# A change to a kernel

A Trainium2 kernel in raw Bass. Each change is traced through the code before it is run; then its result is given, and at the end why.

## The inputs

From the reference program:

~~~python
D_MODEL = 2048
BATCH = 1
SEQ = 256
DEPTH = 1
DEC_BATCH = 8
DEC_SEQ = 1
PAST_LEN = 2048
PAGE_SIZE = 128
F32 = jnp.float32
HEAD_DIM = 128
RET_HEADS = D_MODEL // (2 * HEAD_DIM)
NSA_HEADS = D_MODEL // (2 * HEAD_DIM)
NSA_KV_HEADS = 2
RET_W = RET_HEADS * HEAD_DIM
NSA_W = NSA_HEADS * HEAD_DIM
KV_W = NSA_KV_HEADS * HEAD_DIM
MIX_W = RET_W + NSA_W
RET_CHUNK = 128
RET_ROPE_THETA = 10000.0
ROPE_THETA = 500000.0
ROT_DIM = HEAD_DIM // 4
CMP_BLOCK = 64
SEL_TOPK = 16
WINDOW = 512
WIN_Q_BLOCK = 128
SEL_Q_BLOCK = 64
N_GROUPS = 4
EXPERTS_PER_GROUP = 8
N_EXPERTS = N_GROUPS * EXPERTS_PER_GROUP
EXPERT_TOPK = 2
D_EXPERT = 512
MOE_BLOCK = 128
LN_EPS = 1e-5
GN_EPS = 1e-5
NEG = -1e30
DEEPNORM_ALPHA = (2 * DEPTH) ** 0.25
DEEPNORM_BETA = (8 * DEPTH) ** -0.25
SPLITS = (RET_W, RET_W, RET_W, RET_W, NSA_W, KV_W, KV_W, KV_W, KV_W, KV_W, KV_W, NSA_HEADS * 3)
IN_W = sum(SPLITS)
kernel_name = 'retnet_nsa_hymba_hmoe_deepnorm_step'
~~~

The reference program's inputs, by name, type and shape:

~~~text
x_prompt: float32 [1, 256, 2048]
x_sample: float32 [8, 1, 2048]
cache_cmp_k: float32 [1, 160, 128, 2, 128]
cache_cmp_v: float32 [1, 160, 128, 2, 128]
cache_sel_k: float32 [1, 160, 128, 2, 128]
cache_sel_v: float32 [1, 160, 128, 2, 128]
cache_win_k: float32 [1, 8, 512, 2, 128]
cache_win_v: float32 [1, 8, 512, 2, 128]
state_ret: float32 [1, 8, 8, 128, 128]
page_table: int32 [8, 16]
w_in: float32 [1, 2048, 6680]
w_cmp_k: float32 [1, 64, 128]
w_cmp_v: float32 [1, 64, 128]
ret_gn_g: float32 [1, 1024]
w_o: float32 [1, 2048, 2048]
ln1_g: float32 [1, 2048]
ln1_b: float32 [1, 2048]
w_group: float32 [1, 2048, 4]
b_group: float32 [1, 4]
w_expert: float32 [1, 2048, 32]
b_expert: float32 [1, 32]
w_gate: float32 [1, 32, 2048, 512]
w_up: float32 [1, 32, 2048, 512]
w_down: float32 [1, 32, 512, 2048]
ln2_g: float32 [1, 2048]
ln2_b: float32 [1, 2048]
~~~

## The kernel

This version passes the check below. Parts that the changes do not touch are left out, as marked.

~~~python
from contextlib import ExitStack
import numpy as np
import concourse.bass as bass
from concourse import mybir
F32 = mybir.dt.float32
I32 = mybir.dt.int32
ALU = mybir.AluOpType
F32R = mybir.dt.float32r
ACT = mybir.ActivationFunctionType
AX_X = mybir.AxisListType.X
P = 128
D = 2048
KT = D // P
NP_TOK, NS_TOK = 256, 8
T = NP_TOK + NS_TOK
TOK = ((0, 128), (128, 128), (256, 8))
DH = 128
H = 8
# ... lines 19 to 24 left out
CHUNK = 512
# ... lines 26 to 31 left out
BS = 32
NOVER = 2 * T // BS
N_FIRST, WIDE_AT = 2, (9, 16)
N_WIDE = len(WIDE_AT)
NB = NE + N_WIDE
POSITION = tuple(e for e in range(NE) for _ in range(1 + (e in WIDE_AT)))
FIRST_BLOCK = tuple(POSITION.index(e) for e in range(NE))
BY_RANK = WIDE_AT + tuple(e for e in range(N_FIRST, NE) if e not in WIDE_AT) + tuple(range(N_FIRST))
# ... lines 40 to 46 stand in the diff
SCALE = DH ** -0.5
ALPHA = 2.0 ** 0.25
NEG = -1e30
EPS = 1e-5
RET_SCALE = DH ** -0.5
def _rope_table(pos, rot, theta):
# ... lines 53 to 55 left out
def _layout(parts):
    at, places = 0, {}
    for name, a in parts:
# ... lines 59 to 61 left out
    for name, a in parts:
        table[:a.shape[0], places[name][0]:places[name][0] + a.shape[1]] = a
    return table, places
def constants():
# ... lines 66 to 78 left out
    prompt = [
        ("ident", np.eye(P)), ("dmask", dmask), ("causal", causal),
# ... lines 81 to 86 left out
        ("eps", np.full((P, 1), EPS)),
# ... lines 88 to 90 left out
    router = [
        ("ident", np.eye(P)), ("eps", np.full((P, 1), EPS)),
# ... lines 93 to 109 left out
    sample = [
        ("own", eye8), ("own_add", (eye8 - 1.0) * -NEG),
# ... lines 112 to 116 left out
        ("earlier", np.tile((b33[None] < b33[:, None]).reshape(1, -1) * 1.0, (16, 1))),
# ... lines 118 to 129 left out
    def link(self, ins):
        ins.then_inc(self.sem, 1)
        self.k += 1
        self.eng.wait_ge(self.sem, self.value())
# ... lines 134 to 158 left out
SLOT = 4 * CHUNK
NSLOT = 17
# ... lines 161 to 169 left out
FRONT_SLOTS = 3
# ... lines 171 to 181 left out
def phase_f(nc, block, a, o, m, sem):
    arena, ps, ft, cst = m.arena, m.ps, m.xt, m.cst
    _, CP = constants()[0]
    c_ = lambda n, r=P: cst[0:r, CP[n][0]:CP[n][0] + CP[n][1]]
    ident = c_("ident")
    take = Taker(arena, 0, KVC)
    ring = take(FRONT_SLOTS, KT, 2 * DH)
# ... lines 189 to 209 left out
    stats, agg, rstd = take(2, 2, 6), take(2, 2, 2), take(2, 2)
# ... lines 211 to 219 left out
    S = {n: sem(n) for n in names.split()}
# ... lines 221 to 234 left out
    def _(sp):
        for pair, col in enumerate(GROUP_COLS):
# ... lines 237 to 240 left out
            if pair == 0:
                for part in range(4):
                    k4 = slice(4 * part, 4 * part + 4)
                    sp.dma_start(x[:, k4, :], a["x_t"].rearrange("p (k t) -> p k t", k=KT)[:, k4, :]).then_inc(loaded[part], 16)
                    sp.dma_start(ring[:, 0, k4, :], w_in[:, k4, col:col + 2 * DH]).then_inc(loaded[part], 16)
                continue
            for part in (0, 1):
                k8 = slice(8 * part, 8 * part + 8)
                sp.dma_start(ring[:, pair % FRONT_SLOTS, k8, :], w_in[:, k8, col:col + 2 * DH]).then_inc(w_full[pair % FRONT_SLOTS][part], 16)
# ... lines 250 to 255 left out
    def _(pool):
        pool.memset(zero, 0.0).then_inc(S["zero_ready"], 1)
        pool.memset(w_gl, 0.0).then_inc(S["zero_ready"], 1)
        for g in (0, 1):
            src = a["page_table"][4 * g:4 * g + 4, :].rearrange("s n -> (s n)").unsqueeze(1).unsqueeze(2)
            pool.dma_start(page_of[:, g:g + 1], src.broadcast_to([64, 2, 1])).then_inc(S["rows_in"], 16)
# ... lines 262 to 295 left out
        pool.tensor_copy(m.runs.rearrange("p d (h f) -> p d h f", h=H),
                         ident.rearrange("p (f d) -> p d f", d=ND).unsqueeze(2).broadcast_to([P, ND, H, P // ND])).then_inc(S["s_spread"], 1)
# ... lines 298 to 305 left out
    def _(act):
        A = nc.scalar
# ... lines 308 to 311 left out
        def tok_out(p):
            act.wait_ge(S["k_tok"], p + 1)
            A.copy(tok[:, p], ps[:, 2 + p % 2, :].rearrange("p (t c) -> p t c", t=2)).then_inc(S["tok_in"], 1)
# ... lines 315 to 318 left out
        def take_tile(n):
            act.wait_ge(S["tile_done"], n + 1)
            bank = ps[:, n % 2, 0:T]
            if n < 4:
                A.copy(kt[:, n // 2, n % 2], bank).then_inc(S["a_free"], 1)
            elif n < 6:
                A.copy(ck_t[:, n % 2], bank).then_inc(S["a_free"], 1)
            elif n < Q_TILE:
# ... lines 327 to 329 left out
                A.copy(v_t[:, n % 2], bank[:, 0:NP_TOK]).then_inc(S["a_free"], 1)
            elif n < R_TILE:
# ... lines 332 to 334 left out
                A.copy(q_t[:, i % 3], bank).then_inc(S["a_free"], 1)
            else:
                r, j = (n - R_TILE) // 8, (n - R_TILE) % 8
                h = 2 * r + j % 2
                if j in (4, 5):
# ... lines 340 to 342 left out
                    A.copy(rv_t[:, j % 2], bank[:, 0:NP_TOK]).then_inc(S["a_free"], 1)
                elif j in (6, 7):
# ... lines 345 to 347 left out
                    A.activation(rg_t[:, j % 2], bank[:, 0:NP_TOK], ACT.Silu).then_inc(S["a_free"], 1)
# ... lines 349 to 357 left out
        def retained(h):
# ... lines 359 to 361 left out
            A.activation(k_dec[:, u], ps[:, 2 + u, 256:512].rearrange("p (t d) -> p t d", t=2), ACT.Copy,
                         scale=c_("k_dec")[:, h:h + 1]).then_inc(S["r_kv"], 1)
        for n in range(N_TILES + 3):
            if n == 2:
                act.wait_ge(S["gl_in"], 16)
                act.wait_ge(S["zero_ready"], 2)
                A.copy(w_gl[:, :, 0:NGL], gl_packed.rearrange("p (k n) -> p k n", k=KT)).then_inc(S["gl_wide"], 1)
# ... lines 369 to 376 left out
            if n in (14, 20):
                out, src = (("s_wk", "win_k"), ("s_wv", "win_v"))[n // 20]
                dst = o[out].rearrange("a s t k d -> (a s) t (k d)")
                act.dma_start(dst[:, 0:WIN - 1, :], a[src][:, 1:WIN, :]).then_inc(S["win_moved"], 16)
            if n == 10:
                act.wait_ge(S["c4_ready"], 1)
                A.copy(kc4, ps[:, 4, 0:8].rearrange("p (k b) -> p k b", k=KV))
                A.copy(vc4[0:4, :], ps[0:4, 4, 256:512]).then_inc(S["c4_in"], 1)
            if n == 12:
                act.wait_ge(S["gl_done"], 1)
                A.copy(gl_sb, ps[:, 4, 0:T]).then_inc(S["gl_ev"], 1)
# ... lines 388 to 397 left out
            if Q_TILE + 3 <= n < R_TILE + 3:
                act.wait_ge(S["n_pt"], n - Q_TILE - 2)
                A.copy(prob_t[:, 0:512], ps[:, 4, :]).then_inc(S["a_pt"], 1)
# ... lines 401 to 409 left out
            if Q_TILE + 3 <= n < R_TILE + 3:
                i = n - Q_TILE - 3
                act.wait_ge(S["n_o"], i + 1)
                A.copy(ft[:, H + i, 0:NP_TOK], ps[:, 7, 0:NP_TOK]).then_inc(S["n_out"], 1)
            if n >= R_TILE + 6:
                r, j = (n - R_TILE) // 8, (n - R_TILE) % 8
                if j in (6, 7):
                    h = 2 * r + j - 6
                    act.wait_ge(S["r_var"], h + 1)
                    A.activation(rstd[:, h % 2], agg[:, h % 2, :, 1], ACT.Sqrt, bias=c_("eps")).then_inc(S["r_std"], 1)
        act.wait_ge(S["s_rows"], 1)
        A.copy(rows[0:64, 0:2, :], ps[0:64, 2, 128:384].rearrange("p (g d) -> p g d", g=2))
        A.copy(rows[0:32, 2, :], ps[0:32, 2, 384:512]).then_inc(S["s_rows_in"], 1)
        act.wait_ge(S["gate_out"], 16)
    @block.vector
    def _(v):
        done = m.dve = Counter(v, m.dve_done)
# ... lines 427 to 435 left out
        def rope_full(n):
# ... lines 437 to 441 left out
            bank = ps[:, n % 2, 0:T]
# ... lines 443 to 445 left out
            v.sem_inc(S["v_free"], 1)
            v.tensor_tensor(by_head(G_RK if is_k else G_RQ)[:, h], r_tmp[0][:, NP_TOK:T], r_tmp[1][:, NP_TOK:T], ALU.add)
            done.link(v.tensor_tensor(out[:, 0:NP_TOK], r_tmp[0][:, 0:NP_TOK], r_tmp[1][:, 0:NP_TOK], ALU.add))
            v.sem_inc(S["r_k" if is_k else "r_q"], 1)
# ... lines 450 to 462 left out
        def shares(i):
# ... lines 464 to 475 left out
            v.sem_inc(S["n_prob"], 1)
# ... lines 477 to 485 left out
        def normed(h):
            u = h % 2
            v.wait_ge(S["r_o"], h + 1)
            bank = ps[:, 4 + u]
# ... lines 490 to 500 left out
            v.tensor_scalar(o_n[:, u, 1], o1[:, u], agg[:, u, 1, 0:1], rstd[:, u, 1:2], ALU.subtract, ALU.mult).then_inc(S["r_on"], 1)
# ... lines 502 to 517 left out
        def pool_sum(u):
# ... lines 519 to 523 left out
            v.sem_inc(S["gath_free"], 1)
            if g:
                v.sem_inc(S["wsl_free"], 1)
# ... lines 527 to 589 left out
        v.sem_inc(S["pooled"], 1)
    @block.tensor
    def _(pe):
        def half(n, part):
# ... lines 594 to 599 left out
            cols = slice(n % 2 * DH, n % 2 * DH + DH)
# ... lines 601 to 725 left out
        def sample_rows():
# ... lines 727 to 730 left out
            pe.transpose(ps[0:32, 2, 3 * P:4 * P], s_t[:, G_KVW, 0:32], ident).then_inc(S["s_rows"], 1)
# ... lines 732 to 793 left out
def phase_s(nc, block, a, o, m, sem):
    arena, ps, xt, ident, tr = m.arena, m.ps, m.xt, m.cst[:, 0:P], m.s_t
# ... lines 796 to 830 left out
    S = {n: sem(n) for n in names.split()}
# ... lines 832 to 916 left out
    def _(act):
        A = nc.scalar
        def exps(h):
            act.wait_ge(S["s_nm"], h + 1)
            A.activation(prob[:, h, :], prob[:, h, :], ACT.Exp, bias=nm[:, h, 0:1], accum_out=sums[:, h, 0:1])
            A.activation(probw[:, h, :], probw[:, h, :], ACT.Exp, bias=nm[:, h, 1:2], accum_out=sums[:, h, 1:2]).then_inc(S["s_exp"], 1)
        def turned_probs(h):
            act.wait_ge(S["s_pt"], h + 1)
            A.copy(pt[:, h], ps[:, h, :].rearrange("p (j r) -> p j r", j=4)).then_inc(S["s_pt_a"], 1)
        def keep_out(q):
            act.wait_ge(S["s_vst"], 2 * q + 2)
            A.copy(outs[:, 2 * q:2 * q + 2, :], ps[:, 4 + q, :].rearrange("p (b d) -> p b d", b=2)).then_inc(S["s_out_a"], 1)
        for i in range(2 * NS_TOK):
            if i >= 2:
                act.wait_ge(S["s_scored"], i - 1)
            for c in range(5):
                n = 5 * i + c
                act.wait_ge(S["s_turned"], n + 1)
                A.copy(keys_t[:, i % 2, c], ps[:, 5 + n % 3, :]).then_inc(S["s_keys"], 1)
            if i == 1:
                act.wait_ge(S["s_kct"], 1)
                A.copy(kct.rearrange("p a b -> p (a b)"), ps[:, 3, :]).then_inc(S["s_kct_in"], 1)
            if i == 1:
                act.wait_ge(S["s_v"], 1)
                A.copy(v_row[:, 0:4].rearrange("p s e -> p (s e)"), ps[:, 4, :]).then_inc(S["s_v_in"], 1)
                A.copy(v_row[:, 4:8].rearrange("p s e -> p (s e)"), ps[:, 1, :]).then_inc(S["s_v_in"], 1)
            if i == 2:
                act.wait_ge(S["s_cmax"], 1)
                A.activation(prob_c[0:64, :], prob_c[0:64, :], ACT.Exp, bias=cn[0:64], accum_out=csum[0:64]).then_inc(S["s_cexp"], 1)
# ... lines 946 to 953 left out
        A.activation(std[0:64, :], agg[0:64, 1:2], ACT.Sqrt, bias=m.cst[0:64, CP["eps"][0]:CP["eps"][0] + 1]).then_inc(S["s_std"], 1)
        keep_out(2)
        act.wait_ge(S["s_ft"], 1)
        A.copy(xt[:, 0:H, NP_TOK:T], ps[:, 2, 256:320].rearrange("p (s h) -> p h s", h=H)).then_inc(S["s_ftin"], 1)
        act.wait_ge(S["s_ot"], 1)
        A.copy(xt[:, H:2 * H, NP_TOK:T], ps[:, 0, 0:64].rearrange("p (s h) -> p h s", h=H)).then_inc(S["s_fin"], 1)
# ... lines 960 to 962 left out
    def _(v):
        done = m.dve
        def own_columns(bank, row):
            own = s_("heads")[:, 56:64].unsqueeze(1).broadcast_to([P, 64, H])
# ... lines 967 to 997 left out
        def shares(h):
# ... lines 999 to 1034 left out
        own_add, own = s_("own_add", 64).unsqueeze(2), s_("own", 64).unsqueeze(2)
# ... lines 1036 to 1063 left out
        done.link(v.tensor_tensor(eqt[0:16], eqt[0:16], s_("earlier", 16).rearrange("p (a b) -> p a b", a=NBLK + 1), ALU.mult))
# ... lines 1065 to 1100 left out
    def _(pe):
# ... lines 1102 to 1129 left out
        def turn_peaks(h):
            pe.wait_ge(S["s_peak"], h + 1)
            pe.transpose(ps[0:2, 3, 0:P], mx[:, h, :], ident).then_inc(S["s_mxt"], 1)
        def turn_back(h):
            pe.wait_ge(S["s_top"], h + 1)
            pe.transpose(ps[:, 3, 404:406], m_row[0:2, :], ident[0:2, 0:2]).then_inc(S["s_back"], 1)
        def totals(h):
            pe.wait_ge(S["s_exp"], h + 1)
            pe.matmul(ps[:, 3, 408:410], s_("same_row"), sums[:, h, :], start=True, stop=True).then_inc(S["s_tot"], 1)
# ... lines 1139 to 1146 left out
        def values(b):
            h, u, i = b // 4, b % 4, NS_TOK + b
            cols = slice((b % 2) * 256, (b % 2) * 256 + 256)
# ... lines 1150 to 1178 left out
        for i in range(2 * NS_TOK + 1):
# ... lines 1180 to 1223 left out
            if i == 12:
                totals(0)
# ... lines 1226 to 1232 left out
        totals(1)
# ... lines 1234 to 1252 left out
def phase_m(nc, a, o, m, sem):
    arena, ps, xt = m.arena, m.ps, m.xt
    _, _, (cr, CR) = constants()
    r_ = lambda n, r=P: m.cr[0:r, CR[n][0]:CR[n][0] + CR[n][1]]
    ident = r_("ident")
    ring = view(arena, 0, NSLOT, SLOT)
    extra_slots = view(arena, LN0, N_EXTRA, SLOT)
    h = view(arena, H0, 3, D)
    ht = view(arena, LN0, KT, T)
    sums_y = view(arena, LN0, 2, D)
# ... lines 1263 to 1265 left out
    agg, rstd, shift, gb_x = lasting(3, 2), lasting(3), lasting(3), lasting(2, KT)
# ... lines 1267 to 1269 left out
    acc_s, ln_rows, same = late(CHUNK), late(2, CHUNK), late(P)
    fin, s_stat, s_mv, s_dev, s_nmean, s_rstd, same_32 = late(2, 4, 6), late(6), late(2), late(1), late(1), late(1), late(BS)
    sm, top = Taker(arena, TMP0, XT0 - 452), Taker(arena, XT0 - 452, XT0 - 68)
    stats = sm(3, KT, 6)
    gb_r, cols = sm(2, KT), sm(2, n_lg)
    spread, lg_t = top(2, n_lg), top(T)
    gb_in = sm(P)
    bias, lg = sm(n_lg), sm(3, n_lg)
# ... lines 1278 to 1283 left out
    both, sums = sm(3, NE), sm(2, NE)
# ... lines 1285 to 1293 left out
    ye = big(D)
    versus, stepped = view(ye, 0, NE, NE), view(ye, 0, len(STEPS), NE)
    ge, listed = view(ye, 0, NOVER, NE), view(ye, NOVER * NE, NE - N_FIRST, NE)
    at_block, in_block, prod = view(ye, 1536, 3, NE), view(ye, 1632, 3, NE), view(ye, 1728, 2, 3, NE)
    sel_t = m.sel_t
    names = (
# ... lines 1300 to 1306 stand in the diff
    wu = a["w_up"].rearrange("e (p k) f -> e p k f", p=P)
    wd = a["w_down"].rearrange("e (u p j) f -> e u p j f", p=P, j=2)
    n_wo = 16
    final_first = n_wo + 12 * (NE - 1)
    def slot_of(c):
# ... lines 1312 to 1332 left out
    def at_slot(s):
        return ring[:, s] if s < NSLOT else extra_slots[:, s - NSLOT]
    def over_pair(j):
        return (("gate", "up")[j // 2 % 2], j // 4 * 2 + j % 2) if j < 8 else ("down", j - 8)
    n_static = n_wo + 12 * NE
    last_use = {slot_of(c): c for c in range(n_static) if slot_of(c) < NSLOT}
# ... lines 1339 to 1348 stand in the diff
        free = (S["used"], last_use[s] + 1) if c < len(spare) else (S["o_used"], c - len(spare) + 1)
        return s, 16 * fills, free
    position = POSITION
    ends_position = [b + 1 == NB or position[b + 1] != position[b] for b in range(NB)]
    held = [b for b in range(NB) if not ends_position[b]]
    n_units = 9
# ... lines 1355 to 1368 left out
    with nc.Block() as block:
# ... lines 1370 to 1373 left out
        def _(sp):
            def one_weight(s, eid, j, landed):
# ... lines 1376 to 1378 left out
                else:
                    src = (wg if what == "gate" else wu)[eid, :, 4 * i:4 * i + 4, :]
                    sp.dma_start(at_slot(s).rearrange("p (k f) -> p k f", k=4), src).then_inc(landed, 16)
            def weight_pair(s, eid, i, landed):
# ... lines 1383 to 1385 left out
                else:
                    src = (wg, wu)[i % 2][eid, :, i // 2 * 8:i // 2 * 8 + 8, :]
                    sp.dma_start(both.rearrange("p (k f) -> p k f", k=8), src).then_inc(landed, 16)
# ... lines 1389 to 1411 left out
            for k, name in enumerate(("ln2_g", "ln2_b")):
                sp.wait_ge(S["used"], last_use[own[k]] + 1)
                sp.dma_start(ln2[k], a[name].broadcast_to([P, D])).then_inc(S["f_ln"], 16)
            n_over = extra(sp)
            def over(i):
                with sp.If(n_over > i):
# ... lines 1418 to 1425 left out
            for half in (0, 1):
                sp.wait_ge(S["f_o"], half + 1)
                cols = slice(half * D // 2, (half + 1) * D // 2)
                sp.dma_start(o["y_p"][0, 0:P, cols], sums_y[:, 0, cols]).then_inc(S["f_st"], 16)
            sp.wait_ge(S["f_so"], 1)
            for c in range(4):
                sp.dma_start(o["y_s"].rearrange("a b d -> (a b) d")[:, c * CHUNK:(c + 1) * CHUNK], acc_s[BS * c:BS * c + NS_TOK, :]
                             ).then_inc(S["f_st"], 16)
            sp.wait_ge(S["f_st"], 16 * 8)
        @block.gpsimd
        def _(pool):
# ... lines 1437 to 1441 left out
            for j, name in enumerate(("ln2_g", "ln2_b")):
                for c in range(4):
                    pool.dma_start(ln_rows[BS * c:BS * c + NS_TOK, j, :], a[name][:, c * CHUNK:(c + 1) * CHUNK].broadcast_to([NS_TOK, CHUNK])
                                   ).then_inc(S["f_lnq"], 16)
        @block.scalar
        def _(act):
            A = nc.scalar
            for part in range(4):
                act.dma_start(ht[:, 4 * part:4 * part + 4, :],
                              a["x_t"].rearrange("p (k t) -> p k t", k=KT)[:, 4 * part:4 * part + 4, :]).then_inc(S[f"c_x{part}"], 16)
                if part == 0:
# ... lines 1453 to 1457 left out
                    act.dma_start(bias, a["b_r"].broadcast_to([P, n_lg])).then_inc(S["c_in"], 16)
            for n in range(KT):
                act.wait_ge(S["c_tr"], n + 1)
                if n == KT - 1:
                    act.wait_ge(S["c_lt"], 1)
                    A.copy(lg_t[0:n_lg, :], ps[0:n_lg, 4, 0:T]).then_inc(S["c_lt_in"], 1)
                    act.wait_ge(S["c_stats"], 1)
                eight = slice(n * P // KT, (n + 1) * P // KT)
                for t in (0, 1):
                    A.copy(in_order(t, P)[:, eight, :], ps[:, 2 + n % 2, t * P:(t + 1) * P].rearrange("p (q k) -> p q k", k=KT))
                A.copy(in_order(2, NS_TOK)[:, eight, :], ps[0:NS_TOK, 2 + n % 2, 2 * P:3 * P].rearrange("p (q k) -> p q k", k=KT)).then_inc(S["c_rows_in"], 1)
            act.wait_ge(S["c_mv"], 1)
            A.activation(rstd, agg[:, :, 1], ACT.Sqrt, bias=r_("eps")).then_inc(S["c_std"], 1)
            act.wait_ge(S["c_h"], 1)
            for t, (t0, n) in enumerate(TOK):
                A.activation(h[0:n, t], h[0:n, t], ACT.Identity, bias=shift[0:n, t:t + 1], scale=rstd[0:n, t:t + 1]).then_inc(S["c_h"], 1)
# ... lines 1474 to 1478 left out
            def gathered(b):
                act.wait_ge(S["d_gath"], b + 1)
                A.copy(xg.rearrange("p k q -> p (k q)"), ps[:, 2, :]).then_inc(S["d_xg"], 1)
# ... lines 1482 to 1484 left out
            def hidden_turned(b):
                act.wait_ge(S["d_ht"], b + 1)
                A.copy(hs.rearrange("p c u s -> p (c u s)"), ps[:, 1, 0:4 * BS]).then_inc(S["d_hs"], 1)
            def gates_turned(n, first, rows):
                act.wait_ge(S["d_turn"], n + 1)
                A.copy(sel_t[first:first + rows, 0:T], ps[0:rows, 5, 0:T]).then_inc(S["d_turned"], 1)
            def outputs(b, first):
                act.wait_ge(*down_done(b))
                for n in range(4):
                    last = A.copy(ye[first:first + BS, n * CHUNK:(n + 1) * CHUNK], ps[BS * n:BS * n + BS, 4, :])
                last.then_inc(S["d_ye"], 1)
            def over(i):
                with act.If(n_over > i):
                    act.wait_ge(S["o_gath"], i + 1)
                    A.copy(xg.rearrange("p k q -> p (k q)"), ps[:, 2, :]).then_inc(S["o_xg"], 1)
                    act.wait_ge(S["o_turn"], i + 1)
                    A.copy(sel_t[64:96, 0:T], ps[0:BS, 5, 0:T]).then_inc(S["o_turned"], 1)
                    act.wait_ge(S["o_used"], 12 * i + 8)
                    A.activation(hb[64:P, :], ps[0:64, 0, 0:2 * P], ACT.Silu).then_inc(S["o_sil"], 1)
                    act.wait_ge(S["o_ht"], i + 1)
                    A.copy(hs.rearrange("p c u s -> p (c u s)"), ps[:, 1, 0:4 * BS]).then_inc(S["o_hs"], 1)
                    act.wait_ge(S["o_used"], 12 * i + 12)
                    for n in range(4):
                        last = A.copy(ye[64:96, n * CHUNK:(n + 1) * CHUNK], ps[BS * n:BS * n + BS, 4, :])
# ... lines 1509 to 1514 stand in the diff
                    n_over = extra(act)
                if b == final:
# ... lines 1517 to 1522 stand in the diff
                hidden_turned(b)
                if b % 4 == 1 and b < final:
                    gates_turned(b // 4, 0, P)
                if b == 0:
                    act.wait_ge(S["c_idx"], 1)
                if b < final - 1:
                    outputs(b, BS * (b % 4))
                elif b < final:
# ... lines 1531 to 1562 stand in the diff
                act.dma_start(o["y_p"][0, P:2 * P, cols], sums_y[:, 1, cols]).then_inc(S["f_st"], 16)
        @block.vector
        def _(v):
            done = m.dve
            done.link(v.memset(agg, 1.0))
            done.link(v.memset(sel_t[:, T:T_WIDE], 0.0))
            def affine():
# ... lines 1570 to 1575 left out
                v.tensor_reduce(cols[:, 1], w_beta.rearrange("p k n -> p n k"), AX_X, ALU.add)
                v.tensor_reduce(cols[:, 0], w_r.rearrange("p k n -> p n k"), AX_X, ALU.add).then_inc(S["c_cols"], 1)
            def spread_in():
                v.wait_ge(S["c_spread"], 1)
                v.tensor_copy(spread[:, 0], ps[:, 5, 128:128 + n_lg])
                v.tensor_tensor(spread[:, 1], ps[:, 5, 128 + n_lg:128 + 2 * n_lg], bias, ALU.add)
# ... lines 1582 to 1609 left out
            done.link(v.reciprocal(rstd, rstd))
# ... lines 1611 to 1615 left out
            v.tensor_tensor(shift, shift, rstd, ALU.mult).then_inc(S["c_h"], 1)
            for t, (_, n) in enumerate(TOK):
                last = v.scalar_tensor_tensor(lg[0:n, t], lg[0:n, t], rstd[0:n, t:t + 1], spread[0:n, 1], ALU.mult, ALU.add)
# ... lines 1619 to 1627 left out
            first_of(goh, gl, gm, r_("desc4"), NG)
# ... lines 1629 to 1637 left out
            first_of(oh[0], sel, em, r_("desc8"), EPG)
            done.link(v.scalar_tensor_tensor(sel, oh[0], -TAKEN, sel, ALU.mult, ALU.add))
            done.link(v.tensor_reduce(m2, sel, AX_X, ALU.max))
            first_of(oh[1], sel, m2, r_("desc8"), EPG)
            v.tensor_tensor(m1, m2, em, ALU.subtract).then_inc(S["c_sub"], 1)
            v.tensor_tensor(goh, goh, b3(r_("valid"), NG), ALU.mult)
# ... lines 1644 to 1680 left out
            def select(of, first, at, n, over=None):
                def link(ins, name):
                    if over is None:
                        done.link(ins)
                    else:
                        ins.then_inc(S[name], 1)
                        v.wait_ge(S[name], over + 1)
                cols = slice(at, at + n)
# ... lines 1689 to 1722 left out
            def add_outputs(n):
                for u in range(n_units):
                    v.wait_ge(S["d_comb"], n_units * n + u + 1)
                    add_unit(u).then_inc(S["d_add"], 1)
            def own_added():
                for t in (0, 1):
                    v.wait_ge(S["d_pair"], t + 1)
                    for c in range(4):
                        out = sums_y[:, t, c * CHUNK:(c + 1) * CHUNK]
                        v.tensor_tensor(out, out, ps[:, PAIR_BANK[t][c], :], ALU.add).then_inc(S["d_paired"], 1)
                v.wait_ge(S["d_pair"], 3)
                v.tensor_tensor(acc_s, acc_s, ps[:, PAIR_BANK[0][0], :], ALU.add).then_inc(S["d_paired"], 1)
            def residual(c):
                chunk = slice(c * CHUNK, (c + 1) * CHUNK)
                v.wait_ge(S["d_spread"], c + 1)
                v.wait_ge(S["used"], FIRST_EXTRA + N_EXTRA)
                for t, (_, n) in enumerate(TOK):
                    R = slice(0, n) if t < 2 else slice(BS * c, BS * c + n)
                    out = sums_y[R, t, chunk] if t < 2 else acc_s[R]
                    some = in_order(t, n)[:, c * CHUNK // KT:(c + 1) * CHUNK // KT, :]
# ... lines 1743 to 1768 left out
            done.link(v.tensor_tensor(listed[0:1], first_row(place), r_("starts", 1).unsqueeze(2).broadcast_to([1, NE - N_FIRST, NE]), ALU.is_equal))
            done.link(v.tensor_tensor(listed[0:1], listed[0:1], first_row(r_("experts")), ALU.mult))
# ... lines 1771 to 1793 left out
            done.link(v.tensor_tensor(ge[0:1], endb[0:1].unsqueeze(1).broadcast_to([1, NOVER, NE]),
                                      r_("over", 1).unsqueeze(2).broadcast_to([1, NOVER, NE]), ALU.is_le))
# ... lines 1796 to 1799 left out
            v.sem_inc(S["d_ln_free"], 1)
            done.link(v.memset(acc_s, 0.0))
            done.link(v.tensor_reduce(same_32, ident.rearrange("p (a r) -> p r a", a=4), AX_X, ALU.add))
            done.link(v.tensor_scalar(same.rearrange("p (a r) -> p a r", a=4), same_32.unsqueeze(1).broadcast_to([P, 4, BS]), 0.25, None, ALU.mult))
            def over(i):
                with v.If(n_over > i):
# ... lines 1806 to 1810 left out
                    v.tensor_tensor(xs_4, turned_rows, per_row[0], ALU.mult).then_inc(S["o_xm"], 1)
                    v.wait_ge(S["o_xm"], i + 1)
                    v.tensor_tensor(xs_4, xs_4, per_row[1], ALU.add).then_inc(S["o_xs"], 1)
                    v.wait_ge(S["o_sil"], i + 1)
                    v.tensor_tensor(hb[64:P, :], hb[64:P, :], ps[64:P, 0, 0:2 * P], ALU.mult).then_inc(S["o_hb"], 1)
# ... lines 1816 to 1821 stand in the diff
                if b == 4:
                    residual(3)
                if b == HOIST:
                    n_over = extra(v)
                if b == final:
                    v.wait_ge(S["d_ye"], final)
                    for which in (0, 1):
                        v.memset(sel_q[which][:, T:T_WIDE], 0.0)
# ... lines 1830 to 1834 left out
                if 1 <= b < 4:
                    residual(b - 1)
                if b and b + 1 < NB:
                    turned(b + 1)
                if b % 4 == 2 and b // 4 + 1 < N_GROUP:
# ... lines 1840 to 1852 stand in the diff
                v.wait_ge(S["f_rs"], t + 1)
# ... lines 1854 to 1868 stand in the diff
            v.wait_ge(S["f_lnq"], 128)
            v.wait_ge(S["f_sstd"], 1)
            v.reciprocal(s_rstd, s_rstd)
            done.link(v.scalar_tensor_tensor(acc_s, acc_s, s_nmean, ln_rows[:, 0, :], ALU.add, ALU.mult))
            v.scalar_tensor_tensor(acc_s, acc_s, s_rstd, ln_rows[:, 1, :], ALU.mult, ALU.add).then_inc(S["f_so"], 1)
            normed(1)
        @block.tensor
        def _(pe):
            def spare_products(count):
                for _ in range(count):
                    pe.matmul(ps[:, 7, :], ident, m.cr[:, 0:CHUNK], start=True, stop=True)
            def affine_turned():
                pe.wait_ge(S["c_in"], 112)
                pe.transpose(ps[:, 5, 0:2 * KT], gb_in[0:2 * KT, :], ident[0:2 * KT, 0:2 * KT]).then_inc(S["c_gbt"], 1)
            def spread_columns():
                pe.wait_ge(S["c_cols"], 1)
                pe.matmul(ps[:, 5, 128:128 + 2 * n_lg], r_("ones"), cols.rearrange("p j n -> p (j n)"), start=True, stop=True
                          ).then_inc(S["c_spread"], 1)
            def from_tile(n):
# ... lines 1888 to 1890 left out
                for t, (t0, rows) in enumerate(TOK):
                    last = pe.transpose(ps[0:rows, 2 + n % 2, t * P:(t + 1) * P], ht[:, n, t0:t0 + rows], ident)
# ... lines 1893 to 1898 left out
            for n in range(KT):
# ... lines 1900 to 1902 left out
                for k in range(KT):
                    last = pe.matmul(ps[:, n % 2, 0:T], ring[:, PLACE[n], k * P:(k + 1) * P], xt[:, k, :], start=(k == 0), stop=(k == KT - 1))
# ... lines 1905 to 1915 left out
            for t, (t0, n) in enumerate(TOK):
                last = pe.matmul(ps[0:n, 5, t * n_lg:(t + 1) * n_lg], lg_t[0:n_lg, t0:t0 + n], ident[0:n_lg, 0:n_lg], start=True, stop=True)
# ... lines 1918 to 1920 left out
            for t in range(3):
                pe.matmul(ps[:, 5, 32 * t:32 * t + 32], r_("before"), both[:, t], start=True, stop=(t == 0))
                if t:
                    pe.matmul(ps[:, 5, 32 * t:32 * t + 32], r_("ones"), both[:, 0] if t == 1 else sums[:, 0], start=False, stop=True)
            pe.matmul(ps[:, 6, 32:64], r_("ones"), sums[:, 1], start=True, stop=True).then_inc(S["c_cum"], 1)
# ... lines 1926 to 1932 left out
            def turn():
                for q in range(4):
                    last = pe.transpose(ps[:, 3, q * P:(q + 1) * P], xg[:, q, :], ident)
                return last
            def turn_gates(at, width):
                for t, (t0, n) in enumerate(TOK):
                    last = pe.transpose(ps[0:width, 5, t0:t0 + n], pick_w[0:n, t, at:at + width], ident[0:n, 0:n])
                return last
            def repeat_gates(at, bank):
                for t, (t0, n) in enumerate(TOK):
                    for c in range(4):
                        last = pe.matmul(ps[BS * c:BS * c + BS, bank, t0:t0 + n], pick_w[0:n, t, at:at + BS], ident[0:n, 0:n], start=True, stop=True)
                return last
            def hidden(slots, landed, release, freed, between=None):
                for i in range(4):
# ... lines 1948 to 1952 left out
                    for kk in range(4):
                        k = 4 * i + kk
                        for q in range(4):
                            w, at = at_slot(slots[first + 2 * (q // 2)]), kk * CHUNK + q % 2 * (CHUNK // 2)
# ... lines 1957 to 1985 left out
            def combine(n, n_ye, n_turned, rows):
# ... lines 1987 to 1990 left out
                for u in range(n_units):
                    if n_units * n + u >= 3:
                        pe.wait_ge(S["d_add"], n_units * n + u - 2)
# ... lines 1994 to 2002 left out
            def own_rows(bank, which, t, c, start):
                rows = slice(BS * c, BS * c + BS)
                t0, n = TOK[t]
                return pe.matmul(ps[:, bank, :], sel_q[which][rows, t0:t0 + n], yq[which][rows, :], start=start, stop=True)
            def own_samples(bank, which):
                for c in range(4):
                    rows = slice(BS * c, BS * c + BS)
                    last = pe.matmul(ps[rows, bank, :], sel_q[which][rows, 2 * P:T_WIDE], yq[which][rows, :], start=True, stop=True)
                return last
            def own_sums(i):
                if i < 3:
                    pe.wait_ge(S["d_ye"], final)
                    pe.wait_ge(S["d_turned"], N_GROUP)
                    for c in range(4):
                        if i == 2 and c == 3:
                            pe.wait_ge(S["d_paired"], 2)
                        last = own_rows(PAIR_BANK[i - 1][c], 0, i - 1, c, True)
                    last.then_inc(S["d_pair"], 1)
                else:
                    pe.wait_ge(S["d_paired"], 1)
                    own_samples(PAIR_BANK[0][0], 0).then_inc(S["d_pair"], 1)
            def over(i):
                with pe.If(n_over > i):
                    if i == 0:
                        pe.wait_ge(S["f_y"], 1)
# ... lines 2028 to 2031 left out
                    if i:
                        pe.wait_ge(S["o_turned"], i)
                        pe.wait_ge(S["o_add"], n_units * i)
# ... lines 2035 to 2045 left out
                    for u in range(n_units):
                        if n_units * i + u >= 3:
                            pe.wait_ge(S["o_add"], n_units * i + u - 2)
                        unit(u, slice(64, 96), 5 + u % 3).then_inc(S["o_comb"], 1)
                    pe.wait_ge(S["o_add"], n_units * (i + 1))
# ... lines 2051 to 2057 left out
            for b in range(NB):
# ... lines 2059 to 2061 left out
                if b == HOIST:
                    n_over = extra(pe)
                if b == final:
                    pe.wait_ge(S["d_add"], n_units * (N_GROUP - 1))
# ... lines 2066 to 2070 left out
                last = hidden(slots[0:8], [landed[0:2], [], landed[2:4], []], release, S["used"],
                              own_sums if b == final else
                              (lambda i: combine(b // 4 - 1, b, b // 4, slice(0, P)) if i == 2 else None) if b % 4 == 0 and b else None)
# ... lines 2074 to 2086 left out
                if b % 4 == 1 and b < final:
                    if b > 4:
                        pe.wait_ge(S["d_add"], n_units * (b // 4))
# ... lines 2090 to 2092 left out
                    pe.wait_ge(S["d_ye"], b)
                last = down(slots[8:12], [down_landed(position[b], f) for f in range(4)], release, S["used"])
                if not release:
                    last.then_inc(S["d_dn"], 1)
                if b < 4:
# ... lines 2098 to 2121 stand in the diff
                over(0)
                last_sums()
def trunk(nc, a, o):
    with ExitStack() as ctx:
        m = Memory()
        keep_t = ctx.enter_context(nc.sbuf_tensor("keep", [P, KEEP], F32))
        m.arena = ctx.enter_context(nc.sbuf_tensor("arena", [P, END], F32))
        m.ps = ctx.enter_context(nc.psum_tensor("ps", [P, 8, 512], F32))
# ... lines 2130 to 2153 left out
        own = []
        def take(name):
            own.append(nc.alloc_semaphore(name=name))
            return own[-1]
# ... lines 2158 to 2160 left out
        nc.clear_and_free_semaphores(own)
# ... lines 2162 to 2169 left out
def host_layout(i):
# ... lines 2171 to 2173 left out
    x = np.concatenate([i["x_prompt"].reshape(NP_TOK, D), i["x_sample"].reshape(NS_TOK, D)], 0)
# ... lines 2175 to 2204 left out
~~~

## The check

Each version is built for the chip and then run in the instruction-level simulator with its race detector on. The run must end, and the outputs must be finite and agree with the reference within bounds. A version can fail by a data race, a semaphore race, a deadlock, NaN or inf, wrong values, a read of memory that it has not written, or a refusal by the build. The simulator fills memory that was never written with NaN and refuses most reads of bytes that still belong to an earlier tile. The race detector takes semaphore waits and drains, with what follows from them, as order. Queue order serves between TensorE's matmuls and transposes, except in the row-tile case below; on another engine it does not order a compute instruction's write after an earlier compute instruction's read, whatever the distance. It also counts as data races, when nothing orders them, two engines on one PSUM bank and 32-partition quadrant, reads included; two matmuls from different row tiles of one tiling mode into one bank and quadrant; and two Pool instructions in which different Q7 cores both read or both write the same 16 partitions, the cores being counted from each operand's start partition. A wait on an engine's compute instruction covers its earlier compute instructions. Most reads of SBUF or PSUM bytes last written under another tensor's name are refused, padding included.

## Change 1, to the kernel above

~~~diff
--- before.py
+++ after.py
@@ -40,7 +40,6 @@
 STEPS = tuple((r, FIRST_BLOCK[BY_RANK[r]] - FIRST_BLOCK[BY_RANK[r - 1]] - 1) for r in range(1, NE)
               if FIRST_BLOCK[BY_RANK[r]] != FIRST_BLOCK[BY_RANK[r - 1]] + 1)
 N_GROUP = -(-NB // 4)
-SUM_BANK, SAMPLE_BANK = 4, 0
 PAIR_BANK = ((2, 5, 6, 7), (1, 3, 4, 5))
 HOIST = 6
 FAR = 65536.0
@@ -1300,7 +1299,7 @@
         "c_in c_x0 c_x1 c_x2 c_x3 c_gbt c_gw c_cols c_spread c_hp c_tr c_stats c_rows_in c_lt c_lt_in c_mv c_std c_h c_lg c_gx c_sub c_exp c_e c_cum c_order c_idx "
         "used d_ln_zero d_sel d_gath d_xg d_xt d_xm d_xs d_gu d_sil d_hb d_ht d_hs d_dn d_ye d_turn d_turned d_comb d_add d_ln d_spread d_ln_free "
         "d_pair d_paired o_code o_eq o_sel o_gath o_xg o_xt o_xm o_xs o_sil o_hb o_ht o_hs o_ye o_turn o_turned o_comb o_add o_used "
-        "f_ln f_lnq f_y f_comb f_add f_total f_less f_sq f_std f_rs f_smv f_mean f_dev f_var f_sstd f_sub f_o f_so f_st ")
+        "f_ln f_lnq f_y f_comb f_more f_total f_lin f_less f_sq f_var_t f_std f_rs f_smv f_mean f_dev f_var f_sstd f_sub f_o f_so f_st ")
     S = {n: sem(n) for n in names.split()}
     full = m.full
     wg = a["w_gate"].rearrange("e (p k) f -> e p k f", p=P)
@@ -1339,10 +1338,11 @@
     by_use = sorted(range(NSLOT), key=lambda s: last_use[s])
     own, spare = by_use[0:5], by_use[5:]
     assert all(last_use[s] < final_first for s in own)
-    ln2, squares, centred = [ring[:, s] for s in own[0:2]], ring[:, own[3]], ring[:, own[4]]
+    ln2, centred = [ring[:, s] for s in own[0:2]], [ring[:, s] for s in own[3:5]]
     ends = Taker(arena, own[2] * SLOT, (own[2] + 1) * SLOT)
     yq, sel_q = [ends(CHUNK), ends(CHUNK)], [ends(T_WIDE), ends(T_WIDE)]
-    shares, total, less, spread_of = ends(2, 8), ends(2, 4), ends(2), ends(2)
+    shares, total, less, spread_of = ends(2, 8), ends(2), ends(2), ends(2)
+    parts, less_old, y_total = ends(2, 4), ends(2), ends(1)
     def over_slot(c):
         s = spare[c % len(spare)]
         fills = (s in PLACE[0:n_wo]) + 1 + c // len(spare)
@@ -1509,6 +1509,8 @@
                     last.then_inc(S["o_ye"], 1)
                     if i + 1 < NOVER:
                         over(i + 1)
+            def old_total(t):
+                A.activation(ye, sums_y[:, t], ACT.Copy, accum_out=total[:, t:t + 1]).then_inc(S["f_total"], 1)
             gathered(0)
             for b in range(NB):
                 if b == HOIST:
@@ -1517,6 +1519,11 @@
                     act.wait_ge(S["d_turn"], N_GROUP)
                     A.copy(sel_q[0][:, 0:T], ps[:, 5, 0:T])
                     A.copy(sel_q[1][:, 0:T], ps[:, 6, 0:T]).then_inc(S["d_turned"], 1)
+                    for t in (0, 1):
+                        act.wait_ge(S["d_paired"], 4 * t + 4)
+                        if t:
+                            act.wait_ge(S["f_total"], 1)
+                        old_total(t)
                 hidden(b)
                 if b + 1 < NB:
                     gathered(b + 1)
@@ -1531,32 +1538,34 @@
                     act.wait_ge(*down_done(b))
                     A.copy(yq[0], ps[:, 4, :]).then_inc(S["d_ye"], 1)
             act.wait_ge(*down_done(final))
-            A.copy(yq[1], ps[:, 4, :]).then_inc(S["f_y"], 1)
+            A.activation(yq[1], ps[:, 4, :], ACT.Copy, accum_out=y_total).then_inc(S["f_y"], 1)
             over(0)
+            with act.If(n_over > 0):
+                act.wait_ge(S["f_more"], 1)
+                act.wait_ge(S["f_total"], 2)
+                old_total(0)
+                act.wait_ge(S["f_total"], 3)
+                old_total(1)
             A.activation(shares[:, 0, 4:5], r_("eps"), ACT.Sqrt)
-            def totals(t):
+            act.wait_ge(S["f_total"], 2)
+            def deviation(t):
                 for c in range(4):
                     chunk = slice(c * CHUNK, (c + 1) * CHUNK)
-                    act.wait_ge(S["f_add" if t == 0 else "f_comb"], c + (1 if t == 0 else 3))
-                    src = sums_y[:, 0, chunk] if t == 0 else ps[:, SUM_BANK + c, :]
-                    A.activation(squares[:, chunk] if t == 0 else sums_y[:, 1, chunk], src, ACT.Copy, accum_out=total[:, t, c:c + 1]).then_inc(S["f_total"], 1)
-                act.wait_ge(S["f_total"], 4 * t + 4)
-                A.activation(shares[:, t, 0:4], total[:, t, :], ACT.Copy, scale=-1.0 / D, accum_out=less[:, t:t + 1]).then_inc(S["f_less"], 1)
-            def deviation(t):
-                act.wait_ge(S["f_less"], t + 1)
-                A.activation(squares, sums_y[:, t], ACT.Square, bias=less[:, t:t + 1], accum_out=spread_of[:, t:t + 1]).then_inc(S["f_sq"], 1)
-                act.wait_ge(S["f_sq"], t + 1)
-                A.activation(rstd[:, t:t + 1], spread_of[:, t:t + 1], ACT.Sqrt, scale=1.0 / D, bias=r_("eps")).then_inc(S["f_std"], 1)
-            totals(0)
+                    act.wait_ge(S["f_comb"], 4 * t + c + 2)
+                    A.activation(ye[:, chunk], ps[:, 4 * t + c, :], ACT.Square, bias=less[:, t:t + 1], accum_out=parts[:, t, c:c + 1]).then_inc(S["f_sq"], 1)
+                act.wait_ge(S["f_sq"], 4 * t + 4)
+                A.activation(shares[:, t, 0:4], parts[:, t, :], ACT.Copy, scale=1.0 / D, accum_out=spread_of[:, t:t + 1]).then_inc(S["f_var_t"], 1)
+                act.wait_ge(S["f_var_t"], t + 1)
+                A.activation(rstd[:, t:t + 1], spread_of[:, t:t + 1], ACT.Sqrt, bias=r_("eps")).then_inc(S["f_std"], 1)
+            act.wait_ge(S["f_less"], 1)
             deviation(0)
             act.wait_ge(S["f_mean"], 1)
-            A.activation(s_nmean, ps[:, 1, 0:1], ACT.Copy, scale=-1.0).then_inc(S["f_dev"], 1)
+            A.activation(s_nmean, ps[:, 0, 0:1], ACT.Copy, scale=-1.0).then_inc(S["f_dev"], 1)
             act.wait_ge(S["f_dev"], 1)
             A.activation(s_dev, s_mv[:, 0:1], ACT.Square, bias=s_nmean).then_inc(S["f_dev"], 1)
-            totals(1)
+            deviation(1)
             act.wait_ge(S["f_var"], 1)
-            A.activation(s_rstd, ps[:, 1, 1:2], ACT.Sqrt, bias=r_("eps")).then_inc(S["f_sstd"], 1)
-            deviation(1)
+            A.activation(s_rstd, ps[:, 0, 1:2], ACT.Sqrt, bias=r_("eps")).then_inc(S["f_sstd"], 1)
             for half in (0, 1):
                 act.wait_ge(S["f_o"], half + 3)
                 cols = slice(half * D // 2, (half + 1) * D // 2)
@@ -1816,6 +1825,7 @@
                     for u in range(n_units):
                         v.wait_ge(S["o_comb"], n_units * i + u + 1)
                         add_unit(u).then_inc(S["o_add"], 1)
+                    v.wait_ge(S["o_add"], n_units * (i + 1))
                     if i + 1 < NOVER:
                         over(i + 1)
             for b in range(NB):
@@ -1840,13 +1850,16 @@
                     v.wait_ge(S["d_turn"], b // 4 + 1)
                     select(code, P * (b // 4 + 1), 0, P)
             over(0)
+            with v.If(n_over > 0):
+                v.sem_inc(S["f_more"], 1)
+                v.wait_ge(S["f_total"], 4)
             def less_mean(t):
-                v.wait_ge(S["f_less"], t + 1)
-                if t == 0:
-                    v.wait_ge(S["f_ln"], 32)
-                else:
-                    v.wait_ge(S["f_o"], 2)
-                v.scalar_tensor_tensor(centred, sums_y[:, t], less[:, t:t + 1], ln2[0], ALU.add, ALU.mult).then_inc(S["f_sub"], 1)
+                for c in range(4):
+                    chunk = slice(c * CHUNK, (c + 1) * CHUNK)
+                    v.wait_ge(S["f_comb"], 4 * t + c + 2)
+                    v.wait_ge(S["f_sq"], 4 * t + c + 1)
+                    last = v.scalar_tensor_tensor(centred[t][:, chunk], ps[:, 4 * t + c, :], less[:, t:t + 1], ln2[0][:, chunk], ALU.add, ALU.mult)
+                last.then_inc(S["f_sub"], 1)
             def normed(t):
                 v.wait_ge(S["f_std"], t + 1)
                 v.reciprocal(rstd[:, t:t + 1], rstd[:, t:t + 1]).then_inc(S["f_rs"], 1)
@@ -1854,15 +1867,17 @@
                 v.wait_ge(S["f_sub"], t + 1)
                 for half in (0, 1):
                     cols = slice(half * D // 2, (half + 1) * D // 2)
-                    v.scalar_tensor_tensor(sums_y[:, t, cols], centred[:, cols], rstd[:, t:t + 1], ln2[1][:, cols], ALU.mult, ALU.add).then_inc(S["f_o"], 1)
+                    v.scalar_tensor_tensor(sums_y[:, t, cols], centred[t][:, cols], rstd[:, t:t + 1], ln2[1][:, cols], ALU.mult, ALU.add).then_inc(S["f_o"], 1)
+            v.wait_ge(S["f_total"], 2)
+            done.link(v.tensor_scalar(less_old, total, -1.0 / D, None, ALU.mult))
+            v.wait_ge(S["f_lin"], 1)
+            v.scalar_tensor_tensor(less, ps[:, 6, 0:2], -1.0 / D, less_old, ALU.mult, ALU.add).then_inc(S["f_less"], 1)
             v.wait_ge(S["f_comb"], 1)
-            for c in range(4):
-                chunk = slice(c * CHUNK, (c + 1) * CHUNK)
-                v.tensor_tensor(sums_y[:, 0, chunk], sums_y[:, 0, chunk], ps[:, c, :], ALU.add).then_inc(S["f_add"], 1)
-            v.wait_ge(S["f_comb"], 2)
-            done.link(v.tensor_tensor(acc_s, acc_s, ps[:, SAMPLE_BANK, :], ALU.add))
+            done.link(v.tensor_tensor(acc_s, acc_s, ps[:, 7, :], ALU.add))
             done.link(v.bn_stats(s_stat, acc_s))
             v.bn_aggr(s_mv, s_stat).then_inc(S["f_smv"], 1)
+            v.wait_ge(S["f_ln"], 32)
+            v.wait_ge(S["f_less"], 1)
             less_mean(0)
             normed(0)
             less_mean(1)
@@ -2098,24 +2113,25 @@
                     spread(b)
             def last_sums():
                 pe.wait_ge(S["f_y"], 1)
-                def second_sum(c):
-                    pe.matmul(ps[:, SUM_BANK + c, :], ident, sums_y[:, 1, c * CHUNK:(c + 1) * CHUNK], start=True, stop=False)
-                for c in range(4):
-                    last = own_rows(c, 1, 0, c, True)
-                last.then_inc(S["f_comb"], 1)
-                second_sum(0)
-                pe.wait_ge(S["f_add"], 1)
-                own_samples(SAMPLE_BANK, 1).then_inc(S["f_comb"], 1)
-                for c in range(1, 4):
-                    second_sum(c)
-                for c in range(4):
-                    own_rows(SUM_BANK + c, 1, 1, c, False).then_inc(S["f_comb"], 1)
-                pe.wait_ge(S["f_add"], 2)
-                pe.wait_ge(S["f_smv"], 1)
-                pe.matmul(ps[:, 1, 0:1], same, s_mv[:, 0:1], start=True, stop=True).then_inc(S["f_mean"], 1)
+                for t in (0, 1):
+                    last = pe.matmul(ps[:, 6, t:t + 1], sel_q[1][:, t * P:(t + 1) * P], y_total, start=True, stop=True)
+                last.then_inc(S["f_lin"], 1)
+                own_samples(7, 1).then_inc(S["f_comb"], 1)
+                for t in (0, 1):
+                    for c in range(4):
+                        bank = 4 * t + c
+                        if bank == 6:
+                            pe.wait_ge(S["f_less"], 1)
+                        if bank == 7:
+                            pe.wait_ge(S["f_smv"], 1)
+                        pe.matmul(ps[:, bank, :], ident, sums_y[:, t, c * CHUNK:(c + 1) * CHUNK], start=True, stop=False)
+                        own_rows(bank, 1, t, c, False).then_inc(S["f_comb"], 1)
+                pe.wait_ge(S["f_sub"], 1)
+                pe.wait_ge(S["f_sq"], 4)
+                pe.matmul(ps[:, 0, 0:1], same, s_mv[:, 0:1], start=True, stop=True).then_inc(S["f_mean"], 1)
                 pe.wait_ge(S["f_dev"], 2)
-                pe.matmul(ps[:, 1, 1:2], same, s_mv[:, 1:2], start=True, stop=False)
-                pe.matmul(ps[:, 1, 1:2], same, s_dev, start=False, stop=True).then_inc(S["f_var"], 1)
+                pe.matmul(ps[:, 0, 1:2], same, s_mv[:, 1:2], start=True, stop=False)
+                pe.matmul(ps[:, 0, 1:2], same, s_dev, start=False, stop=True).then_inc(S["f_var"], 1)
             with pe.If(n_over < 1):
                 last_sums()
             with pe.Else():
~~~

### Trace

1. Hunks in order.
- `SUM_BANK, SAMPLE_BANK` are removed.
- Semaphores: `f_add` goes; `f_more`, `f_lin`, `f_var_t` come.
- `centred` becomes slots `own[3:5]`; `total` shrinks to 2 columns; `parts`, `less_old`, `y_total` are taken from `ends`.
- ScalarE `old_total(t)` reads `sums_y[:, t]`, writes `ye` and `total`, raises `f_total`.
- It is called twice before `hidden(final)`, behind `d_paired`.
- ScalarE tail: `y_total`, a repeat of `old_total` under `If`, `deviation` from banks 0 to 7, sample statistics in bank 0.
- VectorE `over` waits on `o_add`.
- VectorE: `f_more`; `less_mean` reads PSUM.
- `normed` reads `centred[t]`.
- VectorE forms `less` from bank 6 and reads samples from bank 7.
- TensorE `last_sums` is rewritten.

2. Space and names. `own_samples` gives 32 columns from `2 * P:T_WIDE`, so `T_WIDE` is 288. `ends` holds 1024 + 576 + 16 + 2 + 2 + 2 + 8 + 2 + 1 = 1633 floats of `SLOT` = 2048. The semaphore count grows by two; the full total cannot be formed. The line `assert all(last_use[s] < final_first for s in own)` keeps these slots out of the last expert's weights. ScalarE has waited `down_done(final - 1)` before it first writes `total`.

3. Can the new `d_paired` waits deadlock? `versus` and `turn_gates` use `NE`, and 4 groups of 8 give 32, so `NB` = 34, `N_GROUP` = 9 and the last block is 33. ScalarE waits for `d_paired` 4, then 8, before `hidden(33)`. `d_paired` 8 needs `d_pair` 2 from `own_sums(2)`, which needs `d_ye`, `d_turned` 9 and `d_paired` 2. ScalarE has issued `d_ye` and `d_turned` before its waits, and `gathered(33)` in trip 32. The call of `own_added` is left out. But `own_sums(2)` waits `d_paired` 2 inside TensorE's `hidden`, ahead of group 3's matmuls. So `own_added` must stand before any VectorE wait on the finished hidden product. No cycle forms.

4. `old_total` against its neighbours. The read of `sums_y[:, t]` follows `d_paired` `4 * t + 4`, the last add into that half. It overwrites all of `ye`, last read by `combine(7, ...)` at b = 32. `d_paired` 4 follows `d_pair` 1, a later TensorE instruction, and a wait covers that engine's earlier instructions. The second write of `ye` stands behind `act.wait_ge(S["f_total"], 1)`.

5. Overflow path. TensorE `over(0)` opens with `pe.wait_ge(S["f_y"], 1)`. `f_y` is raised by ScalarE after both `old_total` calls, so `add_unit` writes and the `ye[64:96]` copies follow them. `f_more` is a sequencer increment, which alone is no completion signal, as the Trainium skill, "PSUM — Partial Sum Buffer", warns. The added `v.wait_ge(S["o_add"], n_units * (i + 1))` precedes it at every depth (9, 18, ...), so the adds have finished. ScalarE then raises `f_total` to 3 and 4, and VectorE waits for 4 before reading `total`. Only ScalarE raises `f_total`, each time behind a wait on the previous value.

6. Arithmetic of `less`. Partition `32c + r` of `yq[1]` holds chunk c of row r, since `own_rows` pairs quadrant c with chunk c. `y_total` is that chunk's sum. `sel_q[1]` carries the gates in all four quadrants, so the K = 128 matmul gives each token's sum of the added term. `less` = −(that + `total`)/D, the negative mean of bank contents `sums_y` + `own_rows`. The second `start=True` in bank 6 clears bits and leaves column 0's data, per the same skill page. `spread_of` is the sum of four `parts` over D, and the `scale` has left the `Sqrt`, so D divides once.

7. Who read banks 6 and 7 before the early writes? The removed `f_add` wait used to precede them. VectorE read them in `own_added` (increments 3 and 4). ScalarE waited `d_paired` 8 before raising `f_y`, and TensorE waits `f_y`. ScalarE's own copy from bank 6 is also covered by `f_y`. `add_unit` reads are covered by `d_add` 72 and, on overflow, by `pe.wait_ge(S["o_add"], n_units * (i + 1))`. The same chain orders TensorE's new read of `sums_y[:, 0]`.

8. Bank 2 is read at `d_paired` 9, beyond that chain. By step 3, `own_added` precedes VectorE's product for block 33, which feeds `hs`, `down` and `f_y`. The connecting waits are left out; the write to bank 2 still stands behind `f_y` as before.

9. The bank loop by hand. `f_comb` is 1 after the samples, and bank k raises it to k + 2.
- Bank 0: ScalarE waits 2 and raises `f_sq` 1; VectorE waits `f_comb` 2 and `f_sq` 1.
- Bank 3: 5 and 4.
- Bank 6: TensorE first waits `f_less` 1, raised by the instruction that reads `ps[:, 6, 0:2]`.
- Bank 7: TensorE waits `f_smv` 1, which follows the linked read of `ps[:, 7, :]`; readers use 9 and 8.
The two readers never share a bank at once. Each bank gets one full-array matmul and one row-tile matmul, which are of different tiling modes, and `own_samples` puts tile c in quadrant c.

10. Bank 0 reuse. The mean matmul waits `f_sub` 1 and `f_sq` 4, which cover both readers, and `s_mv` is covered by the earlier `f_smv` wait. The variance matmuls wait `f_dev` 2, after ScalarE's read of column 0. ScalarE's second read waits `f_var`.

11. Progress of the tail. VectorE raises `f_less` and `f_smv` needing only `f_total`, `f_lin` and `f_comb` 1. TensorE then finishes all eight banks. `deviation(0)` gives `f_sq` 4, `less_mean(0)` gives `f_sub` 1, then come `f_mean`, `f_dev` 2, `deviation(1)`, `f_var` and `f_sstd`. VectorE's `less_mean(1)` needs only `f_sq` 5 to 8. Every wait has its increment upstream.

12. Remaining same-engine hazards and operands.
- `less_old` is linked, and that link also covers the earlier `acc_s` write.
- VectorE's read of `less` follows `v.wait_ge(S["f_less"], 1)`.
- `deviation(0)` writes `ye` behind `f_total` 2, and behind 4 through `f_less` on overflow; `deviation(1)` is behind `f_sq` 4.
- `normed(t)` overwrites `sums_y[:, t]` after `f_comb` `4t + 5` covers TensorE's reads.
- The dropped `f_o` 2 wait guarded one shared `centred`; there are now two.
- Each new VectorE instruction has one PSUM tensor input and an SBUF output.

13. Weighing. No race, cycle or wrong count follows from the printed lines. The riskiest new access is the immediate write of banks 6 and 7 after `f_y`, closed by `act.wait_ge(S["d_paired"], 4 * t + 4)` ahead of `f_y`. The bank 2 chain and the semaphore total remain partly unseen. The version is expected to pass.

Verdict before the run: it passes the check (chance of passing: 82 in 100).

### Result

The version passed the check.

## Why change 1 passed

A near version failed with a data race:

~~~text
PsumBankConflict: PSUM bank conflict (core 0): DVE READ(ps) and the earlier Activation READ(ps) both use PSUM bank 0, partitions 0-31, and nothing orders them: the earlier instruction is Activation instruction #588 and engine DVE is only synchronized with Activation instructions through #586.
Prior Instruction I-7558 : ACT Activation wait:S[f_comb]>=2 out=[dt.float32@arena_set+49992:[[52040, 128], [1, 512]], dt.float32@arena_set+26198:[[52040, 128], [1, 1]]] in=[dt.float32@ps_set:[[4096, 128], [1, 512]], dt.float32@arena_set+26194:[[52040, 128], [1, 1]], 1, 0] func=ActivationFunctionType.Square  update:S[f_sq]++1
[cut]
~~~

From that version to this one:

~~~diff
--- before.py
+++ after.py
@@ -1858,4 +1858,5 @@
                     chunk = slice(c * CHUNK, (c + 1) * CHUNK)
                     v.wait_ge(S["f_comb"], 4 * t + c + 2)
+                    v.wait_ge(S["f_sq"], 4 * t + c + 1)
                     last = v.scalar_tensor_tensor(centred[t][:, chunk], ps[:, 4 * t + c, :], less[:, t:t + 1], ln2[0][:, chunk], ALU.add, ALU.mult)
                 last.then_inc(S["f_sub"], 1)
@@ -1879,6 +1880,6 @@
             v.wait_ge(S["f_less"], 1)
             less_mean(0)
+            normed(0)
             less_mean(1)
-            normed(0)
             v.wait_ge(S["f_lnq"], 128)
             v.wait_ge(S["f_sstd"], 1)
~~~

The change makes both ScalarE and VectorE read each finished sum straight from `ps[:, 4 * t + c, :]`: the `ACT.Square` in `deviation` and the `scalar_tensor_tensor` in `less_mean`. Both are released by the same `f_comb` value, `4 * t + c + 2`, which orders each reader after TensorE but not the readers against each other. The deciding rule is in the Trainium skill, "PSUM — Partial Sum Buffer": two engines on one bank and quadrant collide even when both only read, and colliding readers mostly get wrong data. The message applies the same rule.

The line that holds it is `v.wait_ge(S["f_sq"], 4 * t + c + 1)`. Each Square raises `f_sq` by one, so bank 0 needs 1, bank 3 needs 4 and bank 7 needs 8.

The near version lacks that line; it also runs `less_mean(1)` before `normed(0)`, an order that moves no read of bank 0. Its earlier instruction, I-7558, waits `S[f_comb]>=2`, runs Square and raises `f_sq`: it is `deviation(0)` on bank 0. The message as cut does not name the VectorE read; the only one of bank 0 after `f_less`, which ScalarE waits for before that Square, is `less_mean(0)` at `c` = 0, ordered after ScalarE only through #586, short of #588.

The later mean matmul into bank 0 waits `f_sub` 1 and `f_sq` 4, covering both readers. On the chip: not run.

The trace in hindsight. Step 9 decided it, pairing `f_comb` 2 with `f_sq` 1 for bank 0. Step 13 nevertheless ranked banks 6 and 7 as riskiest; the near run failed on the two readers.

False: step 11, "needs only `f_sq` 5 to 8": `less_mean(1)` also waits `f_comb` 6 to 9, which those counts imply. Step 3, "`versus` and `turn_gates` use `NE`": the printed `turn_gates` takes `at` and `width` and names no `NE`; the values 34, 9 and 33 do not depend on it. Step 12, "Each new VectorE instruction has one PSUM tensor input": the `tensor_scalar` forming `less_old` has none; at most one holds.

Steps 3 and 8 rested on the left-out call of `own_added`. The pass settles that chain and the semaphore total for the path run; whether `n_over > 0` was taken is not shown.

To carry over. To carry over, when a change lets ScalarE and VectorE both read a matmul result directly from PSUM, check per bank and quadrant that one reader is ordered after the other, by a wait on the other's semaphore as here or by what follows from other waits and drains; a common wait on TensorE's increment does not keep two readers off the same bank and quadrant.
